# Reordering the score projections of the next-to-last tile in the middle phase, and spreading more one-hot scatter units over its final slots

A Trainium2 kernel in raw Bass, reviewed for correctness before it was run.

## The reference

~~~python
import math
import jax, jax.numpy as jnp
from jax import lax
import numpy as np
D_MODEL = 1024
BATCH = 1
SEQ = 128
DEPTH = 1
DEC_BATCH = 1
DEC_SEQ = 1024
PAST_LEN = 128
GRID_W = 64
CHUNK = 128
A_GROUPS = 4
A_GROUP_DIM = 128
A_WIDTH = A_GROUPS * A_GROUP_DIM
MLA_HEADS = 4
QK_NOPE = 128
QK_ROPE = 64
ROPE_DIM = QK_ROPE
V_DIM = 128
Q_RANK = 384
KV_RANK = 256
B_WIDTH = MLA_HEADS * V_DIM
Q_BLOCK = 128
ROPE_THETA = 10000.0
IN_COLS = 2 * A_WIDTH + Q_RANK + KV_RANK + ROPE_DIM
SPLITS = (A_WIDTH, 2 * A_WIDTH, 2 * A_WIDTH + Q_RANK, 2 * A_WIDTH + Q_RANK + KV_RANK)
MIX_WIDTH = A_WIDTH + B_WIDTH
N_KEYS = 128
N_EXPERTS = N_KEYS * N_KEYS
PEER_HEADS = 8
PEER_HALF = 128
PEER_QDIM = 2 * PEER_HALF
PEER_TOPK = 16
PEER_BLOCK = 128
ALPHA = (2.0 * DEPTH) ** 0.25
BETA = (8.0 * DEPTH) ** -0.25
EPS = 1e-6
kernel_name = "hybrid_diffusion_chunkmlp_mla_peer_step"
def layer_norm(x, g, b):
    xf = x.astype(jnp.float32)
    mu = jnp.mean(xf, -1, keepdims=True)
    var = jnp.mean(jnp.square(xf - mu), -1, keepdims=True)
    y = (xf - mu) * lax.rsqrt(var + EPS)
    return (y * g.astype(jnp.float32) + b.astype(jnp.float32)).astype(x.dtype)
def standardize(x):
    xf = x.astype(jnp.float32)
    mu = jnp.mean(xf, -1, keepdims=True)
    var = jnp.mean(jnp.square(xf - mu), -1, keepdims=True)
    return ((xf - mu) * lax.rsqrt(var + EPS)).astype(x.dtype)
def rms_norm(x, g):
    xf = x.astype(jnp.float32)
    y = xf * lax.rsqrt(jnp.mean(jnp.square(xf), -1, keepdims=True) + EPS)
    return (y * g.astype(jnp.float32)).astype(x.dtype)
def rope_1d(x, pos):
    f = x.shape[-1] // 2
    freqs = 1.0 / (ROPE_THETA ** (jnp.arange(f, dtype=jnp.float32) / f))
    ang = pos[:, None] * freqs[None, :]
    ang = ang.reshape((ang.shape[0],) + (1,) * (x.ndim - 3) + (f,))
    cos, sin = jnp.cos(ang).astype(x.dtype), jnp.sin(ang).astype(x.dtype)
    x1, x2 = x[..., :f], x[..., f:]
    return jnp.concatenate([x1 * cos - x2 * sin, x1 * sin + x2 * cos], axis=-1)
def rope_2d(x, row, col):
    half = x.shape[-1] // 2
    return jnp.concatenate([rope_1d(x[..., :half], row), rope_1d(x[..., half:], col)], axis=-1)
def chunk_sgu(u, v, w_s, b_s):
    B, N, _ = u.shape
    v = standardize(v.reshape(B, N // CHUNK, CHUNK, A_GROUPS, A_GROUP_DIM))
    mixed = jnp.einsum('gpq,bcqgd->bcpgd', w_s, v) + b_s.T[:, :, None]
    return u * mixed.reshape(B, N, A_WIDTH)
def mla_attention(q_nope, q_rope, k_nope, k_rope, v):
    B, N, H, _ = q_nope.shape
    nb = N // Q_BLOCK
    scale = 1.0 / math.sqrt(QK_NOPE + QK_ROPE)
    qn = jnp.moveaxis(q_nope.reshape(B, nb, Q_BLOCK, H, QK_NOPE), 1, 0)
    qr = jnp.moveaxis(q_rope.reshape(B, nb, Q_BLOCK, H, QK_ROPE), 1, 0)
    def one_block(blk):
        bn, br = blk
        s = (jnp.einsum('bqhd,bkhd->bhqk', bn, k_nope)
             + jnp.einsum('bqhr,bkr->bhqk', br, k_rope))
        p = jax.nn.softmax(s.astype(jnp.float32) * scale, axis=-1).astype(v.dtype)
        return jnp.einsum('bhqk,bkhd->bqhd', p, v)
    o = lax.map(one_block, (qn, qr))
    return jnp.moveaxis(o, 0, 1).reshape(B, N, H * V_DIM)
def peer(h, w_pq, sub_keys, u_tab, v_tab):
    B, N, D = h.shape
    T = B * N
    hf = h.reshape(T, D)
    q = (hf @ w_pq).reshape(T, PEER_HEADS, 2, PEER_HALF)
    s = jnp.einsum('thsd,hskd->thsk', q, sub_keys)
    s_top, i_top = lax.top_k(s, PEER_TOPK)
    cand_s = (s_top[:, :, 0, :, None] + s_top[:, :, 1, None, :]).reshape(T, PEER_HEADS, PEER_TOPK * PEER_TOPK)
    cand_i = (i_top[:, :, 0, :, None] * N_KEYS + i_top[:, :, 1, None, :]).reshape(T, PEER_HEADS, PEER_TOPK * PEER_TOPK)
    f_s, f_pos = lax.top_k(cand_s, PEER_TOPK)
    ids = jnp.take_along_axis(cand_i, f_pos, axis=-1)
    g = jax.nn.softmax(f_s.astype(jnp.float32), axis=-1).astype(h.dtype)
    nb = T // PEER_BLOCK
    hb = hf.reshape(nb, PEER_BLOCK, D)
    ib = ids.reshape(nb, PEER_BLOCK, PEER_HEADS * PEER_TOPK)
    gb = g.reshape(nb, PEER_BLOCK, PEER_HEADS * PEER_TOPK)
    def one_block(blk):
        xb, eb, wb = blk
        u = jnp.take(u_tab, eb, axis=0)
        a = jax.nn.gelu(jnp.einsum('tkd,td->tk', u, xb), approximate=False)
        vv = jnp.take(v_tab, eb, axis=0)
        return jnp.einsum('tk,tkd->td', wb * a, vv)
    out = lax.map(one_block, (hb, ib, gb))
    return out.reshape(B, N, D)
def trunk_layer(x, mod, ctx_ckv, ctx_krope, is_latent, w_in, w_s, b_s, g_q, w_qb, g_kv, w_kvb,
                w_o, ln1_g, ln1_b, w_pq, sub_keys, u_tab, v_tab, ln2_g, ln2_b):
    B, N, _ = x.shape
    shift1, scale1, gate1, shift2, scale2, gate2 = [mod[:, i][:, None, :] for i in range(6)]
    h = x * (1.0 + scale1) + shift1
    z = h @ w_in
    ua, va, q_lat, kv_lat, k_rope = jnp.split(z, SPLITS, axis=-1)
    a_out = chunk_sgu(jax.nn.gelu(ua, approximate=False), jax.nn.gelu(va, approximate=False), w_s, b_s)
    q = (rms_norm(q_lat, g_q) @ w_qb).reshape(B, N, MLA_HEADS, QK_NOPE + QK_ROPE)
    q_nope, q_rope = q[..., :QK_NOPE], q[..., QK_NOPE:]
    ckv = rms_norm(kv_lat, g_kv)
    if is_latent:
        rows = N // GRID_W
        row = jnp.repeat(jnp.arange(rows, dtype=jnp.float32), GRID_W)
        col = jnp.tile(jnp.arange(GRID_W, dtype=jnp.float32), rows)
        q_rope = rope_2d(q_rope, row, col)
        k_rope = rope_2d(k_rope, row, col)
        keys_ckv = jnp.concatenate([ctx_ckv, ckv], axis=1)
        keys_kr = jnp.concatenate([ctx_krope, k_rope], axis=1)
    else:
        keys_ckv, keys_kr = ckv, k_rope
    M = keys_ckv.shape[1]
    kv = (keys_ckv @ w_kvb).reshape(B, M, MLA_HEADS, QK_NOPE + V_DIM)
    k_nope, v = kv[..., :QK_NOPE], kv[..., QK_NOPE:]
    b_out = mla_attention(q_nope, q_rope, k_nope, keys_kr, v)
    mix = jnp.concatenate([a_out, b_out], axis=-1) @ w_o
    x = layer_norm(ALPHA * x + gate1 * mix, ln1_g, ln1_b)
    h2 = x * (1.0 + scale2) + shift2
    x = layer_norm(ALPHA * x + gate2 * peer(h2, w_pq, sub_keys, u_tab, v_tab), ln2_g, ln2_b)
    return x, ckv, k_rope
def setup_inputs(seed: int = 0) -> dict:
    key = jax.random.key(seed)
    ks = jax.random.split(key, 32)
    f32 = jnp.float32
    nrm = lambda k, shape, s: jax.random.normal(k, shape, f32) * s
    L, D = DEPTH, D_MODEL
    return {
        "x_prompt": nrm(ks[0], (BATCH, SEQ, D), 1.0),
        "x_sample": nrm(ks[1], (DEC_BATCH, DEC_SEQ, D), 1.0),
        "cache_ckv": nrm(ks[2], (DEC_BATCH, L, PAST_LEN, KV_RANK), 1.0),
        "cache_krope": nrm(ks[3], (DEC_BATCH, L, PAST_LEN, ROPE_DIM), 1.0),
        "c": nrm(ks[4], (DEC_BATCH, D), 1.0),
        "c_ctx": nrm(ks[5], (D,), 1.0),
        "w_mod": nrm(ks[6], (L, D, 6 * D), D ** -0.5),
        "b_mod": nrm(ks[7], (L, 6 * D), 0.01),
        "w_in": nrm(ks[8], (L, D, IN_COLS), D ** -0.5),
        "w_s": nrm(ks[9], (L, A_GROUPS, CHUNK, CHUNK), CHUNK ** -0.5),
        "b_s": 1.0 + nrm(ks[10], (L, A_GROUPS, CHUNK), 0.01),
        "g_q": 1.0 + nrm(ks[11], (L, Q_RANK), 0.01),
        "w_qb": nrm(ks[12], (L, Q_RANK, MLA_HEADS * (QK_NOPE + QK_ROPE)), Q_RANK ** -0.5),
        "g_kv": 1.0 + nrm(ks[13], (L, KV_RANK), 0.01),
        "w_kvb": nrm(ks[14], (L, KV_RANK, MLA_HEADS * (QK_NOPE + V_DIM)), KV_RANK ** -0.5),
        "w_o": nrm(ks[15], (L, MIX_WIDTH, D), BETA * MIX_WIDTH ** -0.5),
        "ln1_g": 1.0 + nrm(ks[16], (L, D), 0.01),
        "ln1_b": nrm(ks[17], (L, D), 0.01),
        "w_pq": nrm(ks[18], (L, D, PEER_HEADS * PEER_QDIM), D ** -0.5),
        "sub_keys": nrm(ks[19], (L, PEER_HEADS, 2, N_KEYS, PEER_HALF), PEER_HALF ** -0.5),
        "u_tab": nrm(ks[20], (L, N_EXPERTS, D), D ** -0.5),
        "v_tab": nrm(ks[21], (L, N_EXPERTS, D), BETA),
        "ln2_g": 1.0 + nrm(ks[22], (L, D), 0.01),
        "ln2_b": nrm(ks[23], (L, D), 0.01),
    }
def reference(x_prompt, x_sample, cache_ckv, cache_krope, c, c_ctx, w_mod, b_mod, w_in, w_s, b_s,
              g_q, w_qb, g_kv, w_kvb, w_o, ln1_g, ln1_b, w_pq, sub_keys, u_tab, v_tab, ln2_g, ln2_b):
    y_p = x_prompt
    new_ckv_list, new_krope_list = [], []
    for l in range(DEPTH):
        mod_ctx = (jax.nn.silu(c_ctx)[None, :] @ w_mod[l] + b_mod[l]).reshape(1, 6, D_MODEL)
        y_p, ckv_l, kr_l = trunk_layer(
            y_p, mod_ctx, None, None, False, w_in[l], w_s[l], b_s[l], g_q[l], w_qb[l], g_kv[l],
            w_kvb[l], w_o[l], ln1_g[l], ln1_b[l], w_pq[l], sub_keys[l], u_tab[l], v_tab[l],
            ln2_g[l], ln2_b[l])
        new_ckv_list.append(ckv_l)
        new_krope_list.append(kr_l)
    new_ckv = jnp.stack(new_ckv_list, axis=1)
    new_krope = jnp.stack(new_krope_list, axis=1)
    y_s = x_sample
    for l in range(DEPTH):
        mod_lat = (jax.nn.silu(c) @ w_mod[l] + b_mod[l]).reshape(c.shape[0], 6, D_MODEL)
        y_s, _, _ = trunk_layer(
            y_s, mod_lat, cache_ckv[:, l], cache_krope[:, l], True, w_in[l], w_s[l], b_s[l], g_q[l],
            w_qb[l], g_kv[l], w_kvb[l], w_o[l], ln1_g[l], ln1_b[l], w_pq[l], sub_keys[l], u_tab[l],
            v_tab[l], ln2_g[l], ln2_b[l])
    return (y_p, y_s, new_ckv, new_krope)
_drawn_inputs = setup_inputs
def setup_inputs(seed=0):
    import zlib
    import numpy as np
    out = dict(_drawn_inputs(seed))
    spreads = {}
    factors = {'cache_ckv': 4.936,
     'cache_krope': 6.761,
     'b_s': 6.266,
     'g_q': 8.0,
     'g_kv': 5.393,
     'ln2_g': 5.634,
     'ln2_b': 5.816}
    for name, (base, spread) in spreads.items():
        noise = np.random.default_rng([zlib.crc32(name.encode()), seed]).standard_normal(out[name].shape)
        drawn = base * np.exp(spread * noise) if base else spread * noise
        out[name] = __import__('jax').numpy.asarray(drawn.astype(out[name].dtype))
    for name, factor in factors.items():
        out[name] = (out[name] * factor).astype(out[name].dtype)
    return out
~~~

## The kernel before

This version passed the check below.

Parts that the change does not touch are left out, as marked.

~~~python
import itertools
import math
from contextlib import ExitStack
import numpy as np
import concourse.bass as bass
from concourse import mybir
F32 = mybir.dt.float32
F32R = mybir.dt.float32r
BF16 = mybir.dt.bfloat16
U32 = mybir.dt.uint32
ALU = mybir.AluOpType
ACT = mybir.ActivationFunctionType
AX = mybir.AxisListType
P = 128
D = 1024
DK = D // P
SEQ, DEC, PAST = 128, 1024, 128
T = SEQ + DEC
NT = T // P
G, GD = 4, 128
AW = G * GD
H, NOPE, ROPE, VD = 4, 128, 64, 128
QR, KVR = 384, 256
QK, KK = QR // P, KVR // P
IN_COLS = 2 * AW + QR + KVR + ROPE
RW = 2 * AW + QR
Z = ((0, AW), (AW, AW), (2 * AW, QR), (2 * AW + QR, KVR + ROPE))
KT = NT + 1
NKS = (KT - 1) * P
CW = 384
SCALE = 1.0 / math.sqrt(NOPE + ROPE)
PH, NKEY, TOPK = 8, 128, 16
HS = 2 * PH
PAIRS = PH * TOPK
NE = NKEY * NKEY
ALPHA = 2.0 ** 0.25
EPS = 1e-6
GRID_W = 64
LOW = -3.0e38
CT = CW // P
TB = 32
CB = CW // TB
UB = 4
U = 8
SW = D + 2 * P
STILES = (6, 7, 8)
DENSE = ((3, 4, 5), (0, 1, 2))
LAST = NT - 1
NS = len(STILES)
ND = len(DENSE)
GRID = NE * CW
ZW = 1024
NZ = GRID // (P * ZW)
EARLY = 16
FILLED = (NZ // 4 + P // TB) * 16
RATE = (2, 4)
DMA_TILES = (3, 0, 1, 2)
ONE_HOT = (4, 5)
ROWS_AT = 13
ZB = DENSE[0].index(DMA_TILES[0]) * P // TB
# ... lines 61 to 65 left out
GROUPS = list(in_turn((1, 1, 2, 1, 2, 3, 2, 0, 3, 0, 0, 0, 0, 0, 0, 0,
# ... lines 67 to 83 left out
def build(nc, a):
    es = ExitStack()
    used = set()
    def sb(stack, name, shape, dt=F32):
        return stack.enter_context(nc.sbuf_tensor(name, shape, dt))
    def sem(name):
        assert name not in used
        used.add(name)
        return es.enter_context(nc.semaphore(name))
    with es:
        x1_dram = nc.dram_tensor("x1_scratch", [T, D], F32, kind="Internal").ap()
        g_dram = [nc.dram_tensor("g_blocks", [CB, P, NKEY, TB], F32, kind="Internal").ap(),
                  nc.dram_tensor("g_cells", [GRID, 1], F32, kind="Internal").ap()]
        pq_dram = nc.dram_tensor("pq_scratch", [4, P, DK * 512], F32, kind="Internal").ap()
        gate_dram = nc.dram_tensor("gate_scratch", [2, P, D], F32, kind="Internal").ap()
        scores_ps = es.enter_context(nc.psum_tensor("scores", [P, 3, 512], F32))
        PS = [scores_ps[:, b, :] for b in range(3)] + [
            es.enter_context(nc.psum_tensor(f"bank{b}", [P, 512], F32)) for b in range(3, 8)]
# ... lines 102 to 106 left out
        mix_dram = nc.dram_tensor("mix_scratch", [NT, P, SW], F32, kind="Internal").ap()
# ... lines 108 to 153 left out
def mixer_inputs(nc, a, sb, sem, PS, ident, modc, sp1, silu, slots, carry, work, big, krT, kT, vv, front, mod_in, g_dram, rounded, mix_dram, tile_in, tile_out):
    with ExitStack() as c:
# ... lines 156 to 191 left out
        NJ, NM = 2 * DK, 4
# ... lines 193 to 211 left out
        PIECES_OF = (4, 4, 2)
        NPC = sum(PIECES_OF)
# ... lines 214 to 228 left out
        with nc.Block() as block:
# ... lines 230 to 335 left out
            def dve_tile(dve, i, m, low=True, end=False):
# ... lines 337 to 394 left out
                else:
# ... lines 396 to 398 left out
                    ch.step(rotate(dve, t2, ps, H))
                    dve.tensor_tensor(slots[:, LAST, D:] if end else t1[:, :], t1[:, :], t2[:, :], ALU.add).then_inc(qr_ready, 1)
            @block.vector
            def _(dve):
# ... lines 403 to 446 left out
            def act_tile(act, i, first=False, last=False, end=False):
# ... lines 448 to 465 left out
                act.wait_ge(qr_mm, 2 * i + 1)
                act.activation(slots[:, LAST, 4 * P:D] if end else sq[:, :], PS[5][:, :], ACT.Copy, scale=SCALE).then_inc(qo_ev, 1)
                if not end:
                    act_gelu(act, i + 1)
# ... lines 470 to 475 left out
                act.wait_ge(tra, i + 1)
                act.activation(slots[:, LAST, 0:4 * P] if end else aout[:, :], PS[5][:, :], ACT.Copy).then_inc(qo_ev, 1)
            @block.scalar
            def _(act):
# ... lines 480 to 607 left out
                project(pe, 1, lowered(1), hT1, hR1, hL1)
                pe.wait_ge(wl, nw * 16)
                finish(pe, 0, first=True)
                with pe.Fori(1, NT - 2) as j:
                    project(pe, j + 1, j + 2 + NPC, hT, hR0, hL0)
                    finish(pe, j)
                project(pe, NT - 1, lowered(NT - 1), hT, hR0, hL0)
                finish(pe, NT - 2)
                pe.wait_ge(mod_in[0], 3 * 16)
                pe.wait_ge(gelu_uv, 2 * NT - 1)
                pe.matmul(PS[0][0:32, :], silu_4[0:1, DK, :], carry[0:1, 512:2 * 512], start=True, stop=False)
                strips(PS[0], pre[:, 0, :])
                finish(pe, NT - 1)
    return pool_out
def middle(nc, a, sb, sem, PS, ident, modc, sp1, silu, slots, carry, work, first_in, big, krT, kT, vv, front, mod_in, x1_dram, gate_dram, g_dram, placed, mix_dram, tile_in, tile_out, a_mm, a_ev, g_in, ga, pq_dram, merged_out, scores_ps):
    NH = NT * H
    NSLOT = NH + 8
    CAND = PAIRS + 8
    W, WEIGHTS = {}, []
    MERGE = {3: 0, 4: 1, 5: 2, 6: 3}
    EARLY_MOD = {0: (("use", 0), ("mod", 2)), 1: (("use", 1), ("mod", 3), ("use", 2)),
                 2: (("mod", 4), ("use", 3), ("mod", 5), ("use", 4)), 3: (("use", 5),)}
    def number(*key):
        W[key] = len(W)
        if key[0] in ("mix", "score") or key[0] == "merge" and key[2] == DK - 1 or key[0] == "mod" and key[1] in (3, 4):
            WEIGHTS.append(key)
    number("mod", 1)
    number("rope", 0)
    for n in range(NSLOT):
        i, h = divmod(n, H)
        for what, ch_ in EARLY_MOD.get(n, ()):
            number(what, ch_)
            if what == "use" and ch_ < 2:
                number("use2", ch_)
        if h == 0:
            if 0 <= i - 1 < NT:
                number("mix", i - 1, 0)
                number("mix", i - 1, 1)
        if h == 1 and 0 <= i - 2 < NT:
            number("score", i - 2, 2)
        if h == 2:
            if 0 <= i - 1 < NT:
                number("turn", i - 1, 0)
                number("turn", i - 1, 1)
            if 0 <= i - 2 < NT:
                number("score", i - 2, 3)
            if i + 1 < NT:
                number("rope", i + 1)
        if h == 3:
            if i - 2 in STILES:
                number("back", i - 2, 0)
                number("back", i - 2, 1)
            if 0 <= i - 1 < NT:
                number("score", i - 1, 0)
                number("score", i - 1, 1)
        if n in MERGE:
            for k in range(DK):
                number("merge", MERGE[n], k)
    for ch_ in (6, 7):
        for kind in ("mod", "use", "use2"):
            number(kind, ch_)
    def groups(n):
        return 1 if n < H else 3
    def grp(n, b):
        return n + b if n < H else H + 3 * (n - H) + b
    def width(n, b):
        return P if n < H else CW
    with ExitStack() as c:
        wr = work[:, :].rearrange("p (b c) -> p b c", b=2)
        pre = front[:, 0:2 * DK * 512].rearrange("p (b c) -> p b c", b=2)
        sub = front[:, 0:2 * D].rearrange("p (l k) -> p l k", l=HS)
        xt = front[:, 2 * D:4 * D].rearrange("p (b d) -> p b d", b=2)
        r, ln_g, ln_b = (front[:, k * D:(k + 1) * D] for k in (8, 6, 7))
        merged = [front[:, at:at + 512] for at in (
            *range(4 * D, 6 * D, 512), *range(9 * D, 10 * D, 512), *range(11 * D, 12 * D, 512))]
        key, eq = (front[:, k * D:(k + 2) * D].bitcast(BF16).rearrange("p (l k s) -> p l k s", l=HS, k=TOPK)
                   for k in (4, 10))
        gate_s = front[:, 12 * D:13 * D]
        top = front[:, 13 * D:13 * D + HS * TOPK].rearrange("p (l k) -> p l k", l=HS)
        ti = front[:, 13 * D + HS * TOPK:13 * D + 2 * HS * TOPK].bitcast(U32).rearrange("p (l k) -> p l k", l=HS)
        pr = sb(c, "pr", [P, NKS])
        prT = sb(c, "prT", [P, NKS])
        on = sb(c, "on", [P, VD])
        bo = sb(c, "bo", [P, H, P])
        nb = sb(c, "nb", [P, 2])
        sums = sb(c, "sums", [P, 2, 3])
        sm = sb(c, "sm", [P, 1])
        ri = sb(c, "ri", [P, 2])
        sel = sb(c, "sel", [3, 2])
        sel_4 = sb(c, "sel4", [P, 2])
        st = sb(c, "st1", [P, 2, 6])
# ... lines 699 to 705 left out
        fp = sb(c, "fp", [P, PH, TOPK], U32)
        abb = sb(c, "abb", [P, 2, PH, TOPK], BF16)
        low = eq[:, 0, 0:PH, :]
        k16 = sb(c, "k16", [P, TOPK, TOPK], BF16)
        hm = sb(c, "hm", [P, PH])
        hi = sb(c, "hi", [P, PH])
        out = cand[:, :, 0:PAIRS]
        qT = sb(c, "qT", [P, H * P], F32R)
        q_pair = r[:, 0:2 * H * ROPE].rearrange("p (h w r) -> p h w r", h=H, w=2)
        ab = out[:, :, :].bitcast(U32).rearrange("p w (h s) -> p w h s", h=PH)
        ex = fs[:, :, :]
        cell = abb[:, :, :, :].rearrange("p w h s -> p (w h s)").bitcast(F32)
        cell0 = sb(c, "cell0", [P, CT + 1])
        token = sb(c, "token", [P, 3], U32)
        mrow = front[0:3, 9 * D:10 * D].rearrange("p (b c) -> p b c", b=2)
        gate_p, eq_high = (front[:, k * D:(k + 1) * D] for k in (10, 11))
        silu_4 = eq_high[:, 512:512 + (DK + 1) * 32].rearrange("p (k m) -> p k m", m=32)
        gl = front[:, 4 * D:6 * D].rearrange("p (m d) -> p m d", m=2)
        eqw = eq[:, :, :, :].rearrange("p (h w) k s -> p h w k s", w=2)
        flat = big[:, :]
        stage = flat[:, 0:2 * NKEY * TB].rearrange("p (b k t) -> p b k t", b=2, k=NKEY)
        ra = flat[:, 2 * NKEY * TB:2 * NKEY * TB + 2 * U * P].rearrange("p (b t k) -> p b t k", b=2, t=U)
        cb = front[:, 10 * D:12 * D].rearrange("p (b t k) -> p b t k", b=2, t=U)
        e2 = prT[:, 0:U * P].bitcast(BF16).rearrange("p (b t k) -> p b t k", b=2, t=U)
        idu = pr[:, 0:P].bitcast(U32)
        idp = pr[:, P:3 * P].bitcast(U32).rearrange("p (w t) -> p w t", w=2)
        idxb = pr[:, 3 * P:5 * P].bitcast(BF16).rearrange("p (d w t) -> p d w t", d=2, w=2)
        wf = pr[:, 5 * P:9 * P].rearrange("p (d w t) -> p d w t", d=2, w=2)
        iob = on[:, 0:P // 2].bitcast(BF16)
        u_first = flat[:, NKEY * TB:NKEY * TB + 2 * D].rearrange("p (b k c) -> p b k c", b=2, k=DK)
        HIDDEN_AT, A_EARLY = {NH + 2: 0, NH + 6: 1}, (PS[0], PS[5])
        NU, BU, UD = P // U, TB // U, 3
        AT = DENSE[0].index(ONE_HOT[0]) * P // TB
        NB = len(ONE_HOT) * P // TB
        gw = work[:, 5 * D:5 * D + CB * UB * TB]
        const, idx_mm, idx_ev, w_ev = (sem(f"r_{n}") for n in ("const", "idxmm", "idxev", "wev"))
        hot, weight_ready, cb_ready, sc_mm, st_ev = (sem(f"r_{n}") for n in ("hot", "row", "cb", "scmm", "stev"))
        st_out = [sem(f"r_stout{k}") for k in range(2)]
        AMID, slot_units, placed_units = {42: 2, 43: 4}, {}, 0
        for n in range(NSLOT):
            slot_units[n] = range(placed_units, placed_units + AMID.get(n, 0))
            placed_units += AMID.get(n, 0)
        rest_units = range(placed_units, len(ONE_HOT) * NU)
        PART_AT = {6: 2, 7: 14}
        wr_in = [sem(f"b_wr{k}") for k in range(2)]
        free = [sem(f"b_free{k}") for k in range(2)]
        w_mm, const_in, x1_out, gate_out = (sem(f"b_{n}") for n in ("wmm", "const", "x1out", "gateout"))
        row_in, x_in = ([sem(f"b_{n}{k}") for k in range(2)] for n in ("rowin", "xin"))
        s_ready, b_ready, e_ev, r_sum, r_ready, t_ready, t_ev, av_ready, n_ready, bo_ev = (
            sem(f"b_{n}") for n in ("s", "b", "e", "rsum", "r", "t", "tev", "av", "n", "bo"))
        k_ready, sel_ready, sp_ready, q_high, q_low = (sem(f"b_{n}") for n in ("k16", "sel", "sp", "qhigh", "qlow"))
        xa, ve_ready, sd_ready, x1_ready, chain = (sem(f"b_{n}") for n in ("xa", "ve", "sd", "x1", "chain"))
        cell_ready, routed = sem("b_cell"), sem("b_routed")
        listed, key_in, key_out, e_in, e_out, decoded = (sem(f"b_{n}") for n in (
            "listed", "keyin", "keyout", "ein", "eout", "dec"))
        def mod_row(ch):
            if ch < 6:
                return carry[:, (1 + ch % 2) * 512:(2 + ch % 2) * 512] if ch else carry[:, 0:512]
            return mrow[0:3, ch % 2, :]
        def arrived(i):
            return (tile_in[i], 16) if i < 2 else (tile_in[2], (LAST - 2) * 16)
        def emptied(*key):
            w = W[key]
            return free[w % 2], w // 2 + 1
        with nc.Block() as block:
            @block.sync
            def _(sp):
                def load(*key):
                    at = WEIGHTS.index(key)
                    if at >= 2:
                        sp.wait_ge(w_mm, W[WEIGHTS[at - 2]] + 1)
                    if key[0] == "score" and key[1] == 0:
                        for m_out in merged_out:
                            sp.wait_ge(m_out, FILLED + 2 * (key[2] + 1) * 16)
                    part = key[1] if key[0] == "merge" else key[-1]
                    src = {"mod": a["w_mod2"], "mix": a["w_o"], "merge": a["w_pqT"], "score": pq_dram}[key[0]]
                    sp.dma_start(wr[:, at % 2, :], src[part, :, :]).then_inc(wr_in[at % 2], 16)
                def load_x(i):
                    if i >= 2:
                        sp.wait_ge(x1_out, (i - 1) * 16)
                        sp.wait_ge(w_mm, W["turn", i - 2, 1] + 1)
                    sp.dma_start(xt[:, i % 2, :], a["x"][i * P:(i + 1) * P, :]).then_inc(x_in[i % 2], 16)
                for n in range(NSLOT):
                    i, h = divmod(n, H)
                    if n == 0:
                        load("mod", 3)
                        load("mod", 4)
                        sp.wait_ge(w_mm, W["mod", 1] + 1)
                        sp.dma_start(pre[:, 1, :], a["w_mod2"][5, :, :]).then_inc(mod_in[1], 16)
                        sp.wait_ge(w_mm, W["mod", 2] + 1)
                        sp.dma_start(sub[:, :, :], a["sub"]).then_inc(const_in, 16)
                        load_x(0)
                        load_x(1)
                        load("merge", 0, DK - 1)
                    if h == 0 and 0 <= i - 1 < NT:
                        load("mix", i - 1, 0)
                        load("mix", i - 1, 1)
                    if n == H:
                        for t in range(2, LAST):
                            sp.dma_start(slots[:, t, :], mix_dram[t, :, :]).then_inc(tile_in[2], 16)
                    if n == NH:
                        sp.wait_ge(av_ready, NH)
                        for k in range(2):
                            sp.dma_start(u_first[:, k, :, :], a["u"][k, :, :, :]).then_inc(first_in[k], 16)
                    if n == H - 1:
                        sp.wait_ge(w_mm, W["mod", 5] + 1)
                        sp.wait_ge(const_in, 16)
                        for dst, src in ((ln_g, "ln1_g"), (ln_b, "ln1_b")):
                            sp.dma_start(dst, a[src]).then_inc(const_in, 16)
                    if n in MERGE and MERGE[n]:
                        load("merge", MERGE[n], DK - 1)
                    if h == 1 and 0 <= i - 2 < NT:
                        load("score", i - 2, 2)
                    if h == 2 and 0 <= i - 2 < NT:
                        load("score", i - 2, 3)
                    if h == 3 and 0 <= i - 1 < NT:
                        load("score", i - 1, 0)
                        load("score", i - 1, 1)
                        sp.wait_ge(x1_ready, i)
                        sp.dma_start(x1_dram[(i - 1) * P:i * P, :], xt[:, (i - 1) % 2, :]).then_inc(x1_out, 16)
                        if i + 1 < NT:
                            load_x(i + 1)
                sp.wait_ge(w_mm, W["score", LAST, 3] + 1)
                sp.dma_start(wr[:, 1, :], a["w_mod2"][6, :, :]).then_inc(wr_in[1], 16)
                for k in range(2):
                    sp.dma_start(work[:, k * D:(k + 1) * D].rearrange("p (k c) -> p k c", k=DK),
                                 a["u"][2 + k, :, :, :]).then_inc(first_in[k], 16)
                    sp.dma_start(work[:, (2 + k) * D:(3 + k) * D], a["v"][k, :, :]).then_inc(first_in[2 + k], 16)
                for k in range(2):
                    sp.dma_start(mrow[2:3, k, :], a["b_row"][6 + k:7 + k, :]).then_inc(row_in[k], 16)
                sp.wait_ge(x1_out, NT * 16)
                sp.dma_start(pre[:, 0, :], a["w_mod2"][7, :, :]).then_inc(mod_in[0], 16)
                def load_g(first, last):
                    for k in range(2):
                        sp.wait_ge(st_out[k], (last - AT) // 2 * 16)
                    sp.dma_start(gw[:, first * UB * TB:last * UB * TB].rearrange("p (c w) -> p c w", c=last - first),
                                 g_dram[0][first:last, :, 0:UB, :].rearrange("c p u t -> p c (u t)")).then_inc(g_in[0], 16)
                for b in range(NB):
                    sp.wait_ge(st_ev, 2 * BU * (b + 1))
                    sp.dma_start(g_dram[0][AT + b, :, :, :], stage[:, b % 2, :, :]).then_inc(st_out[b % 2], 16)
                    if b == NB - 3:
                        sp.wait_ge(w_mm, W["mod", 6] + 1)
                        sp.wait_ge(placed[0], PAIRS * 16)
                        load_g(0, AT + NB - 4)
                    if b == NB - 2:
                        load_g(AT + NB - 4, AT + NB - 2)
                        for ch in (6, 7):
                            sp.wait_ge(*emptied("use", ch))
                            sp.wait_ge(*emptied("use2", ch))
                        for m in range(2):
                            sp.dma_start(gate_dram[m, :, :], gl[:, m, :]).then_inc(gate_out, 16)
                for k in range(4):
                    sp.wait_ge(first_in[k], 16 if k >= 2 else 32)
                sp.wait_ge(x1_out, NT * 16)
                sp.wait_ge(gate_out, 32)
            @block.gpsimd
# ... lines 862 to 878 left out
            def _(pe):
# ... lines 880 to 957 left out
                def merge(g):
# ... lines 959 to 961 left out
                    for k in range(DK):
# ... lines 963 to 966 left out
                        mm.then_inc(w_mm, 1)
                def score(i, g):
                    if g == 0:
                        pe.wait_ge(*emptied("turn", i, 0))
                        pe.wait_ge(*emptied("turn", i, 1))
                    w, ps = weights("score", i, g), bank("score", i, g)
                    for k in range(DK):
                        mm = pe.matmul(ps[:, :], slots[:, i, k * P:(k + 1) * P], w[:, k * 512:(k + 1) * 512],
# ... lines 975 to 1040 left out
                    mm.then_inc(idx_mm, 1)
                def scatter(n):
                    pe.wait_ge(weight_ready, n + 1)
                    pe.wait_ge(cb_ready, n + 1)
                    for e in range(2):
                        f = 2 * n + e
                        if f >= 4:
                            pe.wait_ge(st_ev, f - 3)
                        for t in range(U // 2):
                            k = e * (U // 2) + t
                            mm = pe.matmul(PS[f % 4][:, t * P:(t + 1) * P], cb[:, n % 2, k, :],
                                           ra[:, n % 2, k, :], start=True, stop=True)
                        mm.then_inc(sc_mm, 1)
                mod(1)
                rope(0)
                dots(0)
                for n in range(NSLOT):
                    i, h = divmod(n, H)
                    if n <= NH:
                        turned(n, 0, 2)
                    if n + 1 < NH:
                        dots(n + 1)
                    if n < NH:
                        turned(n, 2, 3)
                    among = n < NH and h == 2 and i >= 1
                    if n < NH and not among:
                        values(n)
                    for what, ch in EARLY_MOD.get(n, ()):
                        if what == "mod":
                            mod(ch)
                        else:
                            use(ch)
                            if ch < 2:
                                second(ch)
                    if h == 0:
                        if 0 <= i - 1 < NT:
                            mix(i - 1, 0)
                            mix(i - 1, 1)
                    if h == 1 and 0 <= i - 2 < NT:
                        score(i - 2, 2)
                    if h == 2:
                        if 0 <= i - 1 < NT:
                            turn(i - 1, 0)
                            if among:
                                values(n, 0, 3)
                            turn(i - 1, 1)
                            if among:
                                values(n, 3)
                        if n == NH + 2:
                            hidden(0)
                        if 0 <= i - 2 < NT:
                            score(i - 2, 3)
                        if i + 1 < NT:
                            rope(i + 1)
                    if h == 3:
                        if i - 2 in STILES:
                            back(i - 2, 0)
                            back(i - 2, 1)
                        if 0 <= i - 1 < NT:
                            score(i - 1, 0)
                            score(i - 1, 1)
                    if n in MERGE:
                        merge(MERGE[n])
                    if n == NH + 2:
                        pe.wait_ge(routed, max(ONE_HOT) + 1)
                        for d in range(len(ONE_HOT)):
                            turn_ids(d)
                    if n == NH + 6:
                        hidden(1)
                    for x in slot_units[n]:
                        scatter(x)
                for j, x in enumerate(rest_units):
                    scatter(x)
                    for ch in (6, 7):
                        at = PART_AT[ch]
                        if at <= j < at + DK:
                            gate_part(ch, j - at)
                        if j == at + DK + 1:
                            use(ch)
                            second(ch)
            @block.scalar
            def _(act):
                def bank(*key):
                    w = W[key]
                    act.wait_ge(w_mm, w + 1)
                    return PS[6 + w % 2], free[w % 2]
                def row(ch):
                    ps, f = bank("mod", ch)
                    act.activation(mod_row(ch)[0:2, :], ps[0:2, :], ACT.Copy).then_inc(f, 1)
                def use(ch):
                    ps, f = bank("use", ch)
                    if 2 <= ch < 6:
                        act.activation(modc[:, 3 * DK + 4 * (ch - 2):3 * DK + 4 * (ch - 1), :],
                                       ps[:, 0:8].rearrange("p (k m) -> p k m", k=4), ACT.Copy).then_inc(f, 1)
                        return
                    to = (gate_p, gate_s[:, :]) if ch < 2 else (gl[:, 0, :], gl[:, 1, :])
                    sl = slice((ch % 2) * 512, (ch % 2) * 512 + 512)
# ... lines 1138 to 1153 left out
                def merge(g):
                    for k in range(DK):
# ... lines 1156 to 1159 left out
                        act.activation(merged[k], ps[:, :], ACT.Copy).then_inc(f, 1)
                def score(i, g):
                    ps, f = bank("score", i, g)
                    if i:
                        act.wait_ge(listed, 4 * (i - 1) + g + 1)
# ... lines 1165 to 1238 left out
                    if i == 1:
                        act.wait_ge(w_mm, W["rope", 0] + 1)
                    if i >= 2:
                        act.wait_ge(x1_ready, i - 1)
                    act.wait_ge(*arrived(i))
                    act.activation(q_pair[:, :, 0, :].bitcast(F32R), slots[:, i, D:].rearrange("p (h r) -> p h r", h=H),
                                   ACT.Copy, scale=SCALE).then_inc(q_high, 1)
                def rope(i):
                    ps, f = bank("rope", i)
                    act.activation(qT[:, :], ps[:, :], ACT.Copy).then_inc(f, 1)
                high(0)
                rope(0)
                exp(0)
                for n in range(NSLOT):
                    i, h = divmod(n, H)
                    if n <= NH:
                        turned(n)
                    if h == 0 and 0 <= n - 2 * H - 1 < (LAST - 1) * H:
                        spread(*divmod(n - 2 * H - 1, H))
                    if h == 0 and 3 <= i < LAST + 2:
                        exps(i - 3)
                    if h == 1 and 0 <= i - 1 < LAST:
                        root(i - 1)
                    if h == 2:
                        if 0 <= i - 1 < NT:
                            modulate(i - 1, 0)
                            modulate(i - 1, 1)
                        if n == NH + 2:
                            gelu(0)
                    if n + 1 < NH:
                        exp(n + 1)
                    if n < NH:
                        norm(n)
                    for what, ch in EARLY_MOD.get(n, ()):
                        if what == "use":
                            use(ch)
                    if h == 0 and i - 1 == LAST:
                        root(LAST)
                    if h == 1 and 0 <= i - 2 < NT:
                        score(i - 2, 2)
                    if h == 1 and i + 1 < NT:
                        high(i + 1)
                    if h == 2 and 0 <= i - 2 < NT:
                        score(i - 2, 3)
                    if h == 2 and i + 1 < NT:
                        rope(i + 1)
                    if h == 3:
                        if i - 2 in STILES:
                            back(i - 2, 0)
                            back(i - 2, 1)
                        if 0 <= i - 1 < NT:
                            score(i - 1, 0)
                            score(i - 1, 1)
                    if n in MERGE:
                        merge(MERGE[n])
                    if 0 <= n - 2 * H - 1 < LAST * H and (h or i == LAST + 2):
                        spread(*divmod(n - 2 * H - 1, H))
                    if h == 0 and i == LAST + 2:
                        exps(i - 3)
                    if n == NH + 2:
                        for d in range(len(ONE_HOT)):
                            ids_row(d)
                    if n == NH + 6:
                        gelu(1)
                    for x in slot_units[n]:
                        weighted(x)
                act.wait_ge(decoded, LAST)
                for j, x in enumerate(rest_units):
                    weighted(x)
                    for ch in (6, 7):
                        if j == PART_AT[ch] + DK:
                            row(ch)
                        if j == PART_AT[ch] + DK + 2:
                            use(ch)
                staged(len(ONE_HOT) * NU - 1)
            @block.vector
            def _(dve):
                ch = Chain(dve, chain)
                ch.step(dve.memset(silu_4[:, :, :], 0.0))
                dve.tensor_reduce(sel_4[:, :], ident[:, :].rearrange("p (q m) -> p m q", q=4)[:, 0:2, :], axis=AX.X, op=ALU.add)
                ch.step(dve.tensor_copy(silu_4[:, 0:DK, 0:2], silu[:, :, :]))
                dve.tensor_tensor(sel[:, :], ident[0:3, 0:2], ident[0:3, 2:3].to_broadcast([3, 2]),
                                  ALU.add).then_inc(sel_ready, 2)
                dve.wait_ge(k_ready, 1)
                def highest(n):
                    dve.wait_ge(s_ready, grp(n, groups(n) - 1) + 1)
                    if n >= 2:
                        dve.wait_ge(e_ev, grp(n - 2, groups(n - 2) - 1) + 1)
                    if groups(n) == 1:
# ... lines 1328 to 1372 left out
                def lists(i, g):
                    sl4 = range(4 * g, 4 * g + 4)
                    dve.wait_ge(*emptied("score", i, g))
                    if i and g == 0:
                        dve.wait_ge(key_out, 4 * i)
# ... lines 1378 to 1507 left out
                for n in range(NSLOT):
# ... lines 1509 to 1513 left out
                    for what, ch_ in EARLY_MOD.get(n, ()):
                        if what == "mod":
                            row(ch_)
                    if h == 1 and 0 <= i - 1 < LAST:
                        residual_out(i - 1)
                    if h == 0 and i >= 3:
                        decode(i - 3)
                    if h == 0 and i - 1 == LAST:
                        residual_in(LAST)
                        residual_out(LAST)
                    if h == 2 and i + 1 < NT:
                        low_part(i + 1)
                    if 0 <= i - 2 < LAST:
                        lists(i - 2, h)
                    if h == 0 and 0 <= i - 1 < LAST:
                        residual_in(i - 1)
                dve.wait_ge(av_ready, NH)
# ... lines 1531 to 1540 left out
def experts(nc, a, sb, sem, PS, slots, carry, work, first_in, lists_of, x1_dram, g_dram, gate_dram, placed, a_mm, a_ev, g_in, ga, big_at):
    NEt = NE // P
    GT = ND * NEt
    R = 6
    VB = 3
    VBUF = [g % 2 if g < 84 else g % 3 for g in range(GT)]
    VUSE = [VBUF[:g].count(VBUF[g]) for g in range(GT)]
    NK = NS * P
    PAIR = [4 * ((g - 2) // 5) + (g - 2) % 5 if g >= 2 and (g - 2) % 5 < 4 else None for g in range(GT)]
    PAIR = [b if b is None or b < NK // 2 else None for b in PAIR]
    PIECES = {1 + 5 * x: divmod(x, 3) for x in range(3 * H + 4)}
    CAND = PAIRS + 8
    listed, key_in, key_out, e_in, e_out, decoded, routed, k_ready, st_out = lists_of
    STORED = (len(ONE_HOT) * P // TB) // 2 * 16
    STARTED = [0, *itertools.accumulate(RATE[p is None] for p in PAIR)]
    NORM = [*DENSE[0], *STILES, *DENSE[1]]
    NSTEP = {NEt + 13: 0, NEt + 28: 1, NEt + 43: 2, GT - 15: 3, GT - 12: 4, GT - 9: 5}
    NOUT = {NEt + 18: 0, NEt + 33: 1, NEt + 48: 2, GT - 14: 3, GT - 11: 4, GT - 8: 5}
    YOUT = {NEt + 28: 0, NEt + 43: 1, NEt + 58: 2, GT - 7: 3, GT - 4: 4, GT - 1: 5}
    BY_TILE = GT - 5
    KEPT = GT - 3
    X1_LATE = GT - 6
    with ExitStack() as c:
# ... lines 1564 to 1629 left out
        ROWS = ((ln_g, a["ln2_g"]), (ln_b, a["ln2_b"]), (gate_0[:, :], gate_dram[0, :, :]),
# ... lines 1631 to 1652 left out
        A, ACC = PS[0:2], PS[2:8]
        with nc.Block() as block:
# ... lines 1655 to 1719 left out
            def _(pool):
                def gather(k):
                    if k >= R:
                        pool.wait_ge(v_done, k - R + 1)
                    if k == STILES.index(LAST) * P:
                        pool.wait_ge(routed, NT)
                    pool.indirect_dma_start(
# ... lines 1727 to 1806 left out
            def _(act):
# ... lines 1808 to 1816 left out
                def spread(half):
                    act.wait_ge(key_in, 2 * half + 2)
                    if half:
                        act.wait_ge(decoded, LAST + 1)
                    act.activation(key[:, :, :, :],
                                   itb[:, 8 * half:8 * half + 8, :].rearrange("p l (k o) -> p l k o", o=1).to_broadcast(
                                       [P, 8, TOPK, TOPK]), ACT.Copy).then_inc(key_out, 1)
                def exps():
                    act.wait_ge(e_in, LAST + 1)
                    act.activation(fs[:, :, :], fs[:, :, :], ACT.Exp).then_inc(e_out, 1)
                def split_u(x):
# ... lines 1828 to 1878 left out
            def _(dve):
# ... lines 1880 to 1923 left out
                def next_8(g):
# ... lines 1925 to 1930 left out
                    ins.then_inc(listed, 1)
                    dve.wait_ge(listed, H * LAST + g + 1)
                    dve.tensor_copy(itb[:, 4 * g:4 * g + 4, :], ti[:, 4 * g:4 * g + 4, :]).then_inc(key_in, 1)
                    pair = top[:, 4 * g:4 * g + 4, :].rearrange("p (h w) k -> p h w k", w=2)
# ... lines 1935 to 1974 left out
                def select(half):
                    part = eq[:, 8 * half:8 * half + 8, :, :]
                    dve.wait_ge(key_out, H * LAST + half + 1)
                    dve.tensor_tensor(part, part, key[:, :, :, :], ALU.mult).then_inc(decoded, 1)
                    dve.wait_ge(decoded, LAST + half + 1)
                    for n in (8, 4, 2):
                        ch.step(dve.tensor_tensor(part[:, :, 0:n, :], part[:, :, 0:n, :], part[:, :, n:2 * n, :], ALU.add))
# ... lines 1982 to 1985 left out
                def store():
# ... lines 1987 to 1989 left out
                    ch.step(ins)
                    dve.scalar_tensor_tensor(slots[:, LAST, D:D + PAIRS].bitcast(U32), out[:, 0, :], float(NKEY),
                                             out[:, 1, :], ALU.mult, ALU.add)
                    dve.wait_ge(e_out, NT)
                    ch.step(dve.tensor_reduce(hm[:, :], fs[:, :, :], axis=AX.X, op=ALU.add))
                    ch.step(dve.reciprocal(hi[:, :], hm[:, :]))
                    dve.tensor_tensor(
                        slots[:, LAST, D + PAIRS:].rearrange("p (h k) -> p h k", h=PH), fs[:, :, :],
                        hi[:, :].rearrange("p (h o) -> p h o", o=1).to_broadcast([P, PH, TOPK]),
                        ALU.mult).then_inc(routed, 1)
# ... lines 2000 to 2116 left out
SHAPES = {"y": [T, D], "new_ckv": [SEQ, KVR], "new_krope": [SEQ, ROPE]}
def kernel(x_prompt, x_sample, cache_ckv, cache_krope, c, c_ctx, w_mod, b_mod, w_in, w_s, b_s,
# ... lines 2119 to 2171 left out
    for name, v in arrays.items():
        v = np.ascontiguousarray(v)
        ins[f"in_{name}"] = v
        aps[name] = nc.dram_tensor(f"in_{name}", v.shape, mybir.dt.from_np(v.dtype), kind="ExternalInput").ap()
    for name, shape in SHAPES.items():
        aps[name] = nc.dram_tensor(f"out_{name}", shape, F32, kind="ExternalOutput").ap()
# ... lines 2178 to 2183 left out
~~~

## The change

The last tile's output mixing and first layer norm form a chain at the end of attention, so the first two score groups of tile 7 move from slot 35 to slot 36, behind `mix(LAST, ...)`, letting that chain start sooner. The numbering, weight loads, PE order and ACT order all move together. The lightly loaded final slots then take nine one-hot scatter units instead of six (`AMID` = `{41: 2, 42: 3, 43: 4}`), which leaves fewer units for the tail loop after the slots.

~~~diff
--- before.py
+++ after.py
@@ -642,8 +642,11 @@
         if h == 0:
             if 0 <= i - 1 < NT:
                 number("mix", i - 1, 0)
                 number("mix", i - 1, 1)
+            if i - 1 == LAST:
+                number("score", i - 2, 0)
+                number("score", i - 2, 1)
         if h == 1 and 0 <= i - 2 < NT:
             number("score", i - 2, 2)
         if h == 2:
             if 0 <= i - 1 < NT:
@@ -656,9 +659,9 @@
         if h == 3:
             if i - 2 in STILES:
                 number("back", i - 2, 0)
                 number("back", i - 2, 1)
-            if 0 <= i - 1 < NT:
+            if 0 <= i - 1 < NT and i != LAST:
                 number("score", i - 1, 0)
                 number("score", i - 1, 1)
         if n in MERGE:
             for k in range(DK):
@@ -740,9 +743,9 @@
         gw = work[:, 5 * D:5 * D + CB * UB * TB]
         const, idx_mm, idx_ev, w_ev = (sem(f"r_{n}") for n in ("const", "idxmm", "idxev", "wev"))
         hot, weight_ready, cb_ready, sc_mm, st_ev = (sem(f"r_{n}") for n in ("hot", "row", "cb", "scmm", "stev"))
         st_out = [sem(f"r_stout{k}") for k in range(2)]
-        AMID, slot_units, placed_units = {42: 2, 43: 4}, {}, 0
+        AMID, slot_units, placed_units = {41: 2, 42: 3, 43: 4}, {}, 0
         for n in range(NSLOT):
             slot_units[n] = range(placed_units, placed_units + AMID.get(n, 0))
             placed_units += AMID.get(n, 0)
         rest_units = range(placed_units, len(ONE_HOT) * NU)
@@ -817,11 +820,15 @@
                     if h == 1 and 0 <= i - 2 < NT:
                         load("score", i - 2, 2)
                     if h == 2 and 0 <= i - 2 < NT:
                         load("score", i - 2, 3)
+                    if h == 0 and i - 1 == LAST:
+                        load("score", i - 2, 0)
+                        load("score", i - 2, 1)
                     if h == 3 and 0 <= i - 1 < NT:
-                        load("score", i - 1, 0)
-                        load("score", i - 1, 1)
+                        if i != LAST:
+                            load("score", i - 1, 0)
+                            load("score", i - 1, 1)
                         sp.wait_ge(x1_ready, i)
                         sp.dma_start(x1_dram[(i - 1) * P:i * P, :], xt[:, (i - 1) % 2, :]).then_inc(x1_out, 16)
                         if i + 1 < NT:
                             load_x(i + 1)
@@ -1075,8 +1082,11 @@
                     if h == 0:
                         if 0 <= i - 1 < NT:
                             mix(i - 1, 0)
                             mix(i - 1, 1)
+                        if i - 1 == LAST:
+                            score(i - 2, 0)
+                            score(i - 2, 1)
                     if h == 1 and 0 <= i - 2 < NT:
                         score(i - 2, 2)
                     if h == 2:
                         if 0 <= i - 1 < NT:
@@ -1095,9 +1105,9 @@
                     if h == 3:
                         if i - 2 in STILES:
                             back(i - 2, 0)
                             back(i - 2, 1)
-                        if 0 <= i - 1 < NT:
+                        if 0 <= i - 1 < NT and i != LAST:
                             score(i - 1, 0)
                             score(i - 1, 1)
                     if n in MERGE:
                         merge(MERGE[n])
@@ -1273,8 +1283,10 @@
                         if what == "use":
                             use(ch)
                     if h == 0 and i - 1 == LAST:
                         root(LAST)
+                        score(i - 2, 0)
+                        score(i - 2, 1)
                     if h == 1 and 0 <= i - 2 < NT:
                         score(i - 2, 2)
                     if h == 1 and i + 1 < NT:
                         high(i + 1)
@@ -1285,9 +1297,9 @@
                     if h == 3:
                         if i - 2 in STILES:
                             back(i - 2, 0)
                             back(i - 2, 1)
-                        if 0 <= i - 1 < NT:
+                        if 0 <= i - 1 < NT and i != LAST:
                             score(i - 1, 0)
                             score(i - 1, 1)
                     if n in MERGE:
                         merge(MERGE[n])
~~~

## The check

The check is the build for the chip, then a run in the instruction-level simulator with its race detector on. The run must end, and the outputs must be finite and agree with the reference within bounds. The ways it can end:

A. it passes
B. a data race: two accesses to the same memory (SBUF, PSUM or DRAM) that nothing orders, a PSUM bank conflict among them
C. a semaphore race: a wait that different increments can meet, or an increment or clear that is not ordered with a wait and can change what the wait sees
D. deadlock or hang: instructions wait on each other for ever, whether the build finds the cycle, the simulator stops, or the run times out
E. NaN or inf turns up in an output or on the way
F. wrong values: finite, but they differ from the reference by more than the check allows
G. a read of memory that was never written or still holds another tile's data, or an access out of bounds
H. the build refuses the kernel: no space, an operand or instruction that the hardware rules do not allow, or a check of the builder such as low-precision accumulation
I. the chip stops the program with an error

## The review, before the run

Constants: NT = 9, LAST = 8, H = 4, NH = 36, NSLOT = 44, DK = 8, U = 8. `NU, BU, UD = P // U, TB // U, 3` gives NU = 16, so there are `len(ONE_HOT) * NU` = 32 scatter units.

**Moved scores, numbering.** `i != LAST` drops score(7, 0) and score(7, 1) at n = 35. `i - 1 == LAST` adds them at n = 36 after mix(8, 0) and mix(8, 1). `number`, SP, PE and ACT agree. Two adjacent pairs trade places in `W` and in `WEIGHTS`, so the parity of every bank `PS[6 + w % 2]` and every buffer `wr[:, at % 2, :]` is kept. Safe.

**Weight loads.** mix(8, 0/1) now waits for score(6, 2/3), and score(7, 0/1) waits for mix(8, 0/1). Between them SP does `sp.wait_ge(av_ready, NH)`. PE satisfies that from `values(35)`, in slot 35, without needing the score load. No cycle.

**ACT and DVE at n = 36.** ACT runs `root(LAST)` and then the two scores. DVE runs `residual_in(LAST)`, `residual_out(LAST)`, then `lists(7, 0)`, which waits for `emptied("score", 7, 0)`. ACT's score waits for `listed` 25 and 26, reached by lists(6, 0) and lists(6, 1) in slots 32 and 33. `spread(7, 0)` comes in slot 37. `turn(7, ...)` ran in slot 34 and `back(7, ...)` runs in slot 39, on either side of the moved scores. No cycle.

**Earlier scatter units.** scatter(0) in slot 41 uses `PS[0]`, held earlier by hidden(0). ACT runs gelu(0) in slot 38, before `weighted(0)`, and scatter waits for `cb_ready`. Unit 4 is the first of the second stage buffer, which overlaps `u_first` (both start at `flat` column 4096). Its matmul follows hidden(1) on PE in slot 42, so evacuation after `sc_mm` is ordered. Unit 8 reuses stage buffer 0, and SP can reach that store because it needs only score(8, 3), units 0 to 3 and other work ahead of unit 8. The bodies of `weighted` and `staged` are not shown.

**The tail loop, the place that deserves the least trust.** The slots now place 2 + 3 + 4 = 9 units. `rest_units = range(placed_units, len(ONE_HOT) * NU)` is therefore range(9, 32): 23 units, with j from 0 to 22. Before there were 26 units, with j up to 25.

`PART_AT = {6: 2, 7: 14}` is not changed, and the chunk 6 and 7 gate work hangs on absolute values of j:

- PE `gate_part(7, ...)` runs at j = 14 to 21 and is reached.
- ACT `row(7)` at `j == PART_AT[ch] + DK`, which is 22, is the last trip and is reached.
- PE `use(7)` and `second(7)` at `j == at + DK + 1`, which is 23, are never issued.
- ACT `use(7)` at `j == PART_AT[ch] + DK + 2`, which is 24, is never issued.

For chunk 6 the values are 11 and 12, which are reached. Nothing after the PE loop makes up for chunk 7, and ACT has only `staged(...)` after its own loop.

SP still waits for that work. At `b == NB - 2` (b = 6) it executes `sp.wait_ge(*emptied("use", ch))` and `sp.wait_ge(*emptied("use2", ch))` for ch = 7. Counting the numbering gives 132 keys before chunk 6, so W["use", 7] = 136 and W["use2", 7] = 137. The waits are `free[0]` >= 69 and `free[1]` >= 69. With one release per key, each semaphore stops at 68, because keys 136 and 137 are never produced or evacuated.

SP therefore stops before the `gate_dram` stores and before storing block 7. PE and ACT can finish their streams, but the Block cannot end and `experts` never starts. The missing gate values cannot reach an output as wrong numbers, since the wait comes before their store.

**Numerics, shapes, space.** No operand, dtype or allocation changes.

Chances: A 2%, B 2%, C 1%, D 92%, E 0.5%, F 1%, G 1%, H 0.4%, I 0.1%.

Forecast: D

## The result

The version deadlocked.

~~~text
DeadlockException: Deadlock detected!
simulate(): machine quiescent with 5 timeline(s) still parked — deadlock:
  core 0 I-1762: parked on SemWait { wait: SyncWait { sync_type: semaphore, id: 181, ant_name: Some("b_free0"), wait_mode: sem_ge_imm, wait_value: Some(69), wait_reg: None }, receive_overhead_ns: 0 }
  core 0 I-9384: parked on SemWait { wait: SyncWait { sync_type: semaphore, id: 97, ant_name: Some("barrier_Pool_Activation_PE_DVE_SP_release"), wait_mode: sem_ge_imm, wait_value: Some(1), wait_reg: None }, receive_overhead_ns: 4 }
  core 0 I-9386: parked on SemWait { wait: SyncWait { sync_type: semaphore, id: 97, ant_name: Some("barrier_Pool_Activation_PE_DVE_SP_release"), wait_mode: sem_ge_imm, wait_value: Some(1), wait_reg: None }, receive_overhead_ns: 12 }
  core 0 I-9388: parked on SemWait { wait: SyncWait { sync_type: semaphore, id: 97, ant_name: Some("barrier_Pool_Activation_PE_DVE_SP_release"), wait_mode: sem_ge_imm, wait_value: Some(1), wait_reg: None }, receive_overhead_ns: 11 }
  core 0 I-9392: parked on SemWait { wait: SyncWait { sync_type: semaphore, id: 96, ant_name: Some("barrier_Pool_Activation_PE_DVE_SP_gather"), wait_mode: sem_ge_imm, wait_value: Some(4), wait_reg: None }, receive_overhead_ns: 8 }
  The program has branches, so an instruction said to be still to come may never run.
  Core 0: SP is stuck at I-1762 (EventSemaphore, just before kernel.py:863): b_free0 (Sem181) is 68 and must be >= 69. Everything found on this core that adds to it has run; DVE I-8932 (TensorTensor, kernel.py:1366) is the last in program order.
  Core 0: DVE is stuck at I-9388 (EventSemaphore, just before kernel.py:2083): barrier_Pool_Activation_PE_DVE_SP_release (Sem97) is 0 and must be >= 1. PL I-9393 (EventSemaphore, just before kernel.py:1749) would add 4, but comes 1 instruction after I-9392, where PL is stuck; 1 more instruction would add to it.
  Core 0: ACT is stuck at I-9384 (EventSemaphore, just before kernel.py:1856): barrier_Pool_Activation_PE_DVE_SP_release (Sem97) is 0 and must be >= 1. PL I-9393 (EventSemaphore, just before kernel.py:1749) would add 4, but comes 1 instruction after I-9392, where PL is stuck; 1 more instruction would add to it.
  Core 0: PL is stuck at I-9392 (EventSemaphore, just before kernel.py:1749): barrier_Pool_Activation_PE_DVE_SP_gather (Sem96) is 3 and must be >= 4. SP I-9389 (Drain, just before kernel.py:1684) would add 1, but comes 8 instructions after I-1762, where SP is stuck; 4 more instructions would add to it.
  ... the rest is left out
~~~

## The repair

A later version passed the same check. Against the failing version:

~~~diff
--- before.py
+++ after.py
@@ -743,19 +743,19 @@
         gw = work[:, 5 * D:5 * D + CB * UB * TB]
         const, idx_mm, idx_ev, w_ev = (sem(f"r_{n}") for n in ("const", "idxmm", "idxev", "wev"))
         hot, weight_ready, cb_ready, sc_mm, st_ev = (sem(f"r_{n}") for n in ("hot", "row", "cb", "scmm", "stev"))
         st_out = [sem(f"r_stout{k}") for k in range(2)]
         AMID, slot_units, placed_units = {41: 2, 42: 3, 43: 4}, {}, 0
         for n in range(NSLOT):
             slot_units[n] = range(placed_units, placed_units + AMID.get(n, 0))
             placed_units += AMID.get(n, 0)
         rest_units = range(placed_units, len(ONE_HOT) * NU)
-        PART_AT = {6: 2, 7: 14}
+        PART_AT = {6: 2, 7: 11}
         wr_in = [sem(f"b_wr{k}") for k in range(2)]
         free = [sem(f"b_free{k}") for k in range(2)]
         w_mm, const_in, x1_out, gate_out = (sem(f"b_{n}") for n in ("wmm", "const", "x1out", "gateout"))
         row_in, x_in = ([sem(f"b_{n}{k}") for k in range(2)] for n in ("rowin", "xin"))
         s_ready, b_ready, e_ev, r_sum, r_ready, t_ready, t_ev, av_ready, n_ready, bo_ev = (
             sem(f"b_{n}") for n in ("s", "b", "e", "rsum", "r", "t", "tev", "av", "n", "bo"))
         k_ready, sel_ready, sp_ready, q_high, q_low = (sem(f"b_{n}") for n in ("k16", "sel", "sp", "qhigh", "qlow"))
         xa, ve_ready, sd_ready, x1_ready, chain = (sem(f"b_{n}") for n in ("xa", "ve", "sd", "x1", "chain"))
         cell_ready, routed = sem("b_cell"), sem("b_routed")
~~~

## Why

**The fault.** The change raised `AMID` from `{42: 2, 43: 4}` to `{41: 2, 42: 3, 43: 4}`. That line sets how many scatter units are placed inside the slots, and so how long the loops after the slots are: `rest_units = range(placed_units, len(ONE_HOT) * NU)`. With `NU = 16` and two one-hot tiles there are 32 units. Before, `range(6, 32)` gave 26 trips, j from 0 to 25. After, `range(9, 32)` gives 23 trips, j from 0 to 22.

Work for gate chunks 6 and 7 hangs on absolute values of j in these loops, through `PART_AT = {6: 2, 7: 14}`, which the change left alone. For chunk 7:

- `gate_part` on PE covers j = 14 to 21, and `row(7)` on ACT comes at j = 22. Both happen.
- PE's `if j == at + DK + 1:` needs j = 23, so `use(7)` and `second(7)` are never emitted.
- ACT's `if j == PART_AT[ch] + DK + 2:` needs j = 24, so its `use(7)` is never emitted.

The old 26 trips reached 24 with one trip to spare. A missed equality in a Python loop gives no error when the kernel is built.

**How the message comes about.** Numbering still counts the missing keys. There are 132 keys before chunk 6, so `W["mod", 6]` to `W["use2", 7]` are 132 to 137. `emptied` returns `free[w % 2], w // 2 + 1`. For `("use", 7)`, w = 136, which means `b_free0 >= 69`.

The waiter is SP. In its store loop at `b == NB - 2` it runs `sp.wait_ge(*emptied("use", ch))` before the two `gate_dram` stores. The holder should be the release after PE's `use(7)` in the tail loop, but no such instruction exists on any engine. The even keys 0 to 134 give 68 releases. The tool says the same: "b_free0 (Sem181) is 68 and must be >= 69. Everything found on this core that adds to it has run".

So this is not a cycle: SP waits for an increment that the program does not contain. The barrier waits follow from it. Pool needs 4 on the gather semaphore and has 3, and SP's `Drain`, which would add 1, lies behind the stuck wait. ACT and DVE stand at the matching release.

**The repair.** Its one changed line is `PART_AT = {6: 2, 7: 11}`. Chunk 7's `gate_part` now runs at j = 11 to 18, `row(7)` at 19, PE's `use(7)` and `second(7)` at 20, and ACT's `use(7)` at 21. All lie within 0 to 22, so the releases exist and SP's wait can be met. This is a cure: the work is emitted again and no wait is weakened.

The value 11 also keeps the numbered order. PE's `use(6)` and `second(6)` come at j = 11, and `for ch in (6, 7)` emits them ahead of `gate_part(7, 0)` on that trip. By trip count 12 would also fit, since 12 + 10 = 22 (not run).

**What has nothing to do with it.** The move of the two score groups of tile 7 from slot 35 to slot 36, in numbering, loads, PE and ACT, stays in the repaired version, which passed. So does the new `AMID`, which did harm here through the old `PART_AT`.

**Not settled.** The bodies that release the `use2` keys are left out, so the link between "kernel.py:1366" and a particular key is open. Had SP got past the first chunk 7 wait, the next one, `b_free1 >= 69` for key 137, would also lack its release by the same count (not run).

## On a chip

It would hang on a chip too, because the increment is absent from the program and SP waits for it for ever. The Trainium skill's page "Debugging Trainium Hangs" lists an unsatisfiable set of semaphore waits as a cause of kernel-level hangs; no chip run is shown.

## The review in hindsight

The review named the fault, the letter and the value in the tool's message.

The deciding step was to treat `AMID` as something that sets a loop length, not only a placement. It worked out `range(9, 32)` as 23 trips and then held the absolute values of j derived from the unchanged `PART_AT` against the last trip, 22. That separated what is still reached (`gate_part(7, ...)`, `row(7)`) from what is not (`use(7)`, `second(7)`, and `use(7)` on ACT).

It then looked for who depends on the missing work. Counting 132 keys before chunk 6 turned `emptied("use", 7)` into `free[0]` >= 69 against 68 releases, which is what the simulator printed. That count also ruled out wrong values, because the wait precedes the gate stores.

It predicted correctly that PE and ACT would finish their streams and that the Block could not end. Its finding that the moved scores are safe is borne out, since the repaired version keeps them and passes.

## What to carry to other kernels

When a change moves work out of a loop, recompute the trip count and hold every condition of the form `j == constant` in that loop against the new last trip. A condition that is never met drops its instructions, here without any build error. If a static numbering still counts the dropped work, a wait derived from that numbering can lack an increment, so compare the total releases on each semaphore with the largest value waited for.
